# A change to a kernel

A Trainium2 kernel in Tile. Each change is traced through the code before it is run; then its result is given, and at the end why.

## The inputs

From the reference program:

~~~python
D_MODEL = 1024
BATCH = 1
SEQ = 1024
DEPTH = 1
CTX_LEN = 256
GRID_W = 64
ATTN_HEADS = 4
ATTN_HEAD_DIM = 64
ATTN_V_DIM = 2 * ATTN_HEAD_DIM
ATTN_QK_W = ATTN_HEADS * 2 * ATTN_HEAD_DIM
ATTN_V_W = ATTN_HEADS * ATTN_V_DIM
CONV_W = 512
CONV_K = 3
MIX_W = ATTN_V_W + CONV_W
PROJ_W = 2 * ATTN_QK_W + ATTN_V_W + 3 * CONV_W
Q_BLOCK = 128
ROPE_BASE = 10000.0
ROT_AXIS = ATTN_HEAD_DIM // 2
N_EXPERTS = 16
CAP_FACTOR = 2
D_EXPERT = 1024
EPS = 1e-6
kernel_name = "hybrid_diffattn_shortconv_ecmoe_dit"
_drawn_inputs = setup_inputs
def setup_inputs(seed: int = 0) -> dict:
    key = jax.random.key(seed)
    ks = jax.random.split(key, 24)
    f32 = jnp.float32
    nrm = lambda k, shape, s: jax.random.normal(k, shape, f32) * s
    gain = lambda k: 1.0 + 0.05 * jax.random.normal(k, (DEPTH, D_MODEL), f32)
    return {
        "x": nrm(ks[0], (BATCH, SEQ, D_MODEL), 1.0),
        "c": nrm(ks[1], (BATCH, D_MODEL), 1.0),
        "ctx": nrm(ks[2], (BATCH, CTX_LEN, D_MODEL), 1.0),
        "c_ctx": nrm(ks[3], (D_MODEL,), 1.0),
        "w_ada": nrm(ks[4], (DEPTH, D_MODEL, 6 * D_MODEL), 0.5 * D_MODEL ** -0.5),
        "b_ada": nrm(ks[5], (DEPTH, 6 * D_MODEL), 0.01),
        "norm_pre_mix": gain(ks[6]),
        "norm_post_mix": gain(ks[7]),
        "norm_pre_ffn": gain(ks[8]),
        "norm_post_ffn": gain(ks[9]),
        "w_in": nrm(ks[10], (DEPTH, D_MODEL, PROJ_W), D_MODEL ** -0.5),
        "conv_w": nrm(ks[11], (DEPTH, CONV_K, CONV_W), CONV_K ** -0.5),
        "lambda_q1": nrm(ks[12], (DEPTH, ATTN_HEAD_DIM), 0.1),
        "lambda_k1": nrm(ks[13], (DEPTH, ATTN_HEAD_DIM), 0.1),
        "lambda_q2": nrm(ks[14], (DEPTH, ATTN_HEAD_DIM), 0.1),
        "lambda_k2": nrm(ks[15], (DEPTH, ATTN_HEAD_DIM), 0.1),
        "subln_g": 1.0 + 0.05 * jax.random.normal(ks[16], (DEPTH, ATTN_V_DIM), f32),
        "w_out": nrm(ks[17], (DEPTH, MIX_W, D_MODEL), MIX_W ** -0.5),
        "w_router": nrm(ks[18], (DEPTH, D_MODEL, N_EXPERTS), D_MODEL ** -0.5),
        "w_gate": nrm(ks[19], (DEPTH, N_EXPERTS, D_MODEL, D_EXPERT), D_MODEL ** -0.5),
        "w_up": nrm(ks[20], (DEPTH, N_EXPERTS, D_MODEL, D_EXPERT), D_MODEL ** -0.5),
        "w_down": nrm(ks[21], (DEPTH, N_EXPERTS, D_EXPERT, D_MODEL), D_EXPERT ** -0.5),
    }
def setup_inputs(seed=0):
    import zlib
    import numpy as np
    out = dict(_drawn_inputs(seed))
    spreads = {}
    factors = {'norm_post_ffn': 3.813,
     'lambda_q1': 2.726,
     'lambda_q2': 8.0,
     'lambda_k2': 3.059,
     'subln_g': 3.413}
    for name, (base, spread) in spreads.items():
        noise = np.random.default_rng([zlib.crc32(name.encode()), seed]).standard_normal(out[name].shape)
        drawn = base * np.exp(spread * noise) if base else spread * noise
        out[name] = __import__('jax').numpy.asarray(drawn.astype(out[name].dtype))
    for name, factor in factors.items():
        out[name] = (out[name] * factor).astype(out[name].dtype)
    return out
~~~

## The kernel

This version passes the check below.

~~~python
import math
from contextlib import ExitStack
import numpy as np
import concourse.bass as bass
import concourse.tile as tile
from concourse import bacc, bass_isa, mybir
from concourse.bass_utils import run_bass_kernel_spmd
F32 = mybir.dt.float32
F32R = mybir.dt.float32r
BF = mybir.dt.bfloat16
I32 = mybir.dt.int32
AF = mybir.ActivationFunctionType
OP = mybir.AluOpType
AX = mybir.AxisListType
PSUM = bass.MemoryType.PSUM
DRAM = bass.MemoryType.DRAM
P = 128
D = 1024
T = 1024
NCTX = 256
NK = T + NCTX
H = 4
E = 16
CAP = 128
KT = 8
EPS = 1e-6
LAM_INIT = 0.8 - 0.6 * math.exp(-0.3 * 0)
SWAP = list(range(16, 32)) + list(range(16))
RAW = 6
KW = 4 * NK
NPA = 25
NPB = 14
NSP = 4
F0 = 24
FA = 6
FB = 4
def consts():
    f = np.float32
    inv = f(10000.0) ** (-np.arange(0, 32, 2, dtype=f) / f(32))
    t = np.arange(T)
    row = (t // 64).astype(f)
    col = (t % 64).astype(f)
    ar = row[:, None] * inv[None, :]
    ac = col[:, None] * inv[None, :]
    ang = np.concatenate([ar, ar, ac, ac], axis=-1).astype(np.float64)
    sign = np.where(np.arange(64) % 32 < 16, -1.0, 1.0)
    cos = np.tile(np.cos(ang).T, (2, 1)).astype(f)
    sin = np.tile((np.sin(ang) * sign).T, (2, 1)).astype(f)
    p = np.arange(P)
    import ml_dtypes
    bf = ml_dtypes.bfloat16
    tri = (p[:, None] < p[None, :]).astype(bf)
    tok = np.zeros((P, KT, 2), bf)
    tok[:, :, 0] = (np.arange(KT) * P)[None, :]
    tok[:, :, 1] = p[:, None]
    return {
        "rope": np.ascontiguousarray(np.stack([cos, sin], 1)),
        "ident": np.eye(P, dtype=f),
        "iota": np.tile(np.arange(P, dtype=f), (P, 1)),
        "tri": tri,
        "tok": tok,
    }
def prep(x, c, ctx, c_ctx, w_ada, b_ada, norm_pre_mix, norm_post_mix, norm_pre_ffn,
         norm_post_ffn, w_in, conv_w, lambda_q1, lambda_k1, lambda_q2, lambda_k2,
         subln_g, w_out, w_router, w_gate, w_up, w_down):
    a = np.asarray
    A = {}
    A["x"] = a(x)[0]
    A["ctx"] = a(ctx)[0]
    A["cv"] = np.stack([a(c)[0], a(c_ctx)]).reshape(2, KT, P).transpose(2, 1, 0)
    wa = a(w_ada)[0]
    A["wa1"] = wa[:, :2 * D].reshape(KT, P, 2 * D).transpose(1, 0, 2)
    A["wa2"] = wa[:, 2 * D:].reshape(KT, P, 4, D).transpose(2, 1, 0, 3)
    A["b2"] = np.tile(a(b_ada)[0, None, :2 * D], (2, 1))
    A["bF"] = a(b_ada)[0, :2 * D].reshape(2, KT, P).transpose(2, 1, 0)
    A["bR"] = a(b_ada)[0, 2 * D:].reshape(4, 1, D)
    A["npm"] = a(norm_pre_mix)[0].reshape(KT, P).T
    A["nrow"] = np.stack([a(norm_post_mix)[0], a(norm_pre_ffn)[0], a(norm_post_ffn)[0]]).reshape(3, 1, D)
    wi = a(w_in)[0]
    wb = wi.reshape(KT, P, 24, P).transpose(2, 1, 0, 3)
    A["wF"] = np.concatenate([wb[:8], wb[12:]], 0)
    A["wV"] = wi[:, 1024:1536].reshape(KT, P, 512).transpose(1, 0, 2)
    A["cw"] = a(conv_w)[0].reshape(3, 4, P).transpose(2, 1, 0)
    A["lam"] = np.concatenate([a(lambda_q1), a(lambda_q2), a(lambda_k1), a(lambda_k2)], 1)
    A["sg"] = a(subln_g)[0].reshape(P, 1)
    A["wO"] = a(w_out)[0].reshape(KT, P, D).transpose(1, 0, 2)
    A["wr"] = a(w_router)[0].reshape(KT, P, E).transpose(1, 0, 2)
    we = np.empty((E, 6, P, KT, 512), np.float32)
    g = a(w_gate)[0].reshape(E, KT, P, 2, 512).transpose(0, 3, 2, 1, 4)
    u = a(w_up)[0].reshape(E, KT, P, 2, 512).transpose(0, 3, 2, 1, 4)
    we[:, 0:4:2] = g
    we[:, 1:4:2] = u
    we[:, 4:6] = a(w_down)[0].reshape(E, 2, 4, P, D).transpose(0, 1, 3, 2, 4).reshape(E, 2, P, KT, 512)
    A["we"] = we
    A.update(consts())
    return {k: np.ascontiguousarray(v) for k, v in A.items()}
def build(tc, nc, I, out, dbg=None):
    V, S, G, PE, SY = nc.vector, nc.scalar, nc.gpsimd, nc.tensor, nc.sync
    dbg = dbg or {}
    EN = mybir.EngineType
    def f(ap):
        return ap.bitcast(F32)
    def split(hi, lo, src):
        S.activation(hi, src, AF.Copy)
        V.tensor_sub(lo, src, f(hi))
    def mm3(ps, wh, wl, mh, ml, first, last):
        PE.matmul(ps, wh, mh, start=first, stop=False)
        PE.matmul(ps, wh, ml, start=False, stop=False)
        PE.matmul(ps, wl, mh, start=False, stop=last)
    es = ExitStack()
    with es:
        es.enter_context(tc.manual_schedule(engines={EN.PE, EN.SP}))
        cp = es.enter_context(tc.tile_pool(name="cp", bufs=1))
        sm = es.enter_context(tc.tile_pool(name="sm", bufs=4))
        dr = es.enter_context(tc.tile_pool(name="dr", bufs=1, space=DRAM))
        pgA = es.enter_context(tc.tile_pool(name="pgA", bufs=NPA))
        psB = es.enter_context(tc.tile_pool(name="psB", bufs=3, space=PSUM))
        def pool(stack, name, bufs=1, **kw):
            return stack.enter_context(tc.tile_pool(name=name, bufs=bufs, reuse_waits="tile", **kw))
        def page(p, name, dt=F32, shape=(P, D)):
            return p.tile(list(shape), dt, name=name, tag="pg")
        def bank(shape, name):
            return psB.tile(list(shape), F32, name=name, tag="b")
        def rsqrt(ss, n, w=1):
            z = sm.tile([P, 5, w], F32, name=f"nz{w}")
            x, i, y, nh, t = (z[:, k, :] for k in range(5))
            i = i.bitcast(I32)
            V.tensor_scalar(x, ss, 1.0 / n, EPS, op0=OP.mult, op1=OP.add)
            V.tensor_scalar(i, x.bitcast(I32), 1, None, op0=OP.logical_shift_right)
            V.tensor_scalar(y.bitcast(I32), i, -1.0, float(0x5F3759DF), op0=OP.mult, op1=OP.add)
            V.tensor_scalar(nh, x, -0.5, None, op0=OP.mult)
            for _ in range(3):
                if w == 1:
                    V.scalar_tensor_tensor(t, y, nh[:, 0:1], y, op0=OP.mult, op1=OP.mult)
                else:
                    V.tensor_mul(t, y, y)
                    V.tensor_mul(t, t, nh)
                V.scalar_tensor_tensor(y, t, 1.5, y, op0=OP.add, op1=OP.mult)
            return y
        qS = [dr.tile([KT, P, 2, 2, P], F32, name=f"qS{h}") for h in range(H)]
        kS = [dr.tile([P, 2, NK], F32, name=f"kS{h}") for h in range(H)]
        vS = dr.tile([H, P, 2, 10, P], F32, name="vS")
        mS = dr.tile([KT, P, 2, KT, P], F32, name="mS")
        bS = dr.tile([4, 1, D], F32, name="bS")
        xnS = dr.tile([T, D], F32, name="xnS")
        ffS = dr.tile([T, D], F32, name="ffS")
        def const(n, shape, dt=F32, eng=SY):
            t = cp.tile(shape, dt, name=n)
            eng.dma_start(out=t, in_=I[n])
            return t
        cv = const("cv", [P, KT, 2])
        npm = const("npm", [P, KT])
        ident = const("ident", [P, P])
        ones = cp.tile([P, 1], F32, name="ones")
        V.memset(ones, 1.0)
        onesr = cp.tile([P, P], F32R, name="onesr")
        V.tensor_copy(out=onesr, in_=ones.to_broadcast([P, P]))
        onesb = cp.tile([P, P], BF, name="onesb")
        V.memset(onesb, 1.0)
        silu = cp.tile([P, KT, 2], F32, name="silu")
        sg_ = cp.tile([P, KT, 2], F32, name="sgm")
        S.activation(sg_, cv, AF.Exp, scale=-1.0)
        V.tensor_scalar(sg_, sg_, 1.0, None, op0=OP.add)
        V.reciprocal(sg_, sg_)
        V.tensor_mul(silu, cv, sg_)
        aF = cp.tile([P, KT, 2], F32, name="aF")
        shF = cp.tile([P, KT, 2], F32, name="shF")
        xh, xl = [], []
        eP = ExitStack()
        psA = pool(eP, "psA0", 5, space=PSUM)
        def acc(name="acc"):
            return psA.tile([P, 512], F32, name=name, tag="acc")
        e1 = ExitStack()
        xcp = pool(e1, "xcp")
        ch = [xcp.tile([P, NCTX], F32R, name=f"ch{k}") for k in range(KT)]
        cl = [xcp.tile([P, NCTX], F32R, name=f"cl{k}") for k in range(KT)]
        def wblock(cb):
            raw = page(pgA, "wraw", shape=(P, KT, P))
            SY.dma_start(out=raw, in_=I["wF"][cb])
            wh = page(pgA, "wh", F32R, (P, KT, P))
            wl = page(pgA, "wl", F32R, (P, KT, P))
            split(wh, wl, raw)
            return wh, wl
        e0 = ExitStack()
        wap = pool(e0, "wa", 3)
        xp = pool(e0, "xp")
        jp = pool(e0, "jp", 2)
        mrow = jp.tile([2, 2 * D], F32, name="mrow", bufs=1)
        SY.dma_start(out=mrow, in_=I["b2"])
        pm = [acc("pmod") for _ in range(4)]
        for kk in range(KT):
            w = wap.tile([P, 2 * D], F32, name="wa")
            SY.dma_start(out=w, in_=I["wa1"][:, kk, :])
            for q in range(4):
                PE.matmul(pm[q][0:2, :], silu[:, kk, :], w[:, q * 512:q * 512 + 512], start=(kk == 0),
                          stop=(kk == KT - 1))
        for q in range(4):
            sl = slice(q * 512, q * 512 + 512)
            V.tensor_add(mrow[:, sl], pm[q][0:2, :], mrow[:, sl])
        pmT = bank([P, 2, KT, 2], "pmT")
        for wh in range(2):
            for kt in range(KT):
                o = (wh * KT + kt) * P
                PE.transpose(out=pmT[:, wh, kt, :], in_=mrow[:, o:o + P], identity=ident[0:2, 0:2])
        V.tensor_copy(out=shF, in_=pmT[:, 0])
        V.scalar_tensor_tensor(aF, pmT[:, 1], 1.0, npm[:, :, None].to_broadcast([P, KT, 2]), op0=OP.add, op1=OP.mult)
        for kt in range(KT):
            xh.append(page(pgA, f"xh{kt}", F32R))
            xl.append(page(pgA, f"xl{kt}", F32R))
        xt = {}
        def load_x(grp):
            w = len(grp)
            ss = sm.tile([P, w], F32, name=f"ssx{w}")
            for j, i in enumerate(grp):
                xt[i] = xp.tile([P, D], F32, name=f"x{i}")
                src = I["x"][i * P:(i + 1) * P, :] if i < 8 else I["ctx"][(i - 8) * P:(i - 7) * P, :]
                SY.dma_start(out=xt[i], in_=src)
                junk = jp.tile([P, D], BF, name="junk")
                S.activation(junk, xt[i], AF.Square, accum_out=ss[:, j:j + 1])
            r = rsqrt(ss, D, w)
            for j, i in enumerate(grp):
                V.tensor_scalar(xt[i], xt[i], r[:, j:j + 1], None, op0=OP.mult)
        def xpose(i0, n, ci, hi, lo, kt):
            ps = bank([P, 512], "pT")
            for j in range(n):
                PE.transpose(out=ps[:, j * P:(j + 1) * P], in_=xt[i0 + j][:, kt * P:(kt + 1) * P], identity=ident)
            w = n * P
            full = jp.tile([P, 512], F32, name="full")
            S.activation(full[:, :w], ps[:, :w], AF.Identity, bias=shF[:, kt, ci:ci + 1], scale=aF[:, kt, ci:ci + 1])
            split(hi, lo, full[:, :w])
        def proj(ps, w, hf):
            sl = slice(hf * 512, hf * 512 + 512)
            for kt in range(KT):
                mm3(ps, w[0][:, kt, :], w[1][:, kt, :], xh[kt][:, sl], xl[kt][:, sl], kt == 0, kt == KT - 1)
        load_x((0, 1, 2, 3))
        wk = wblock(4)
        wq = wblock(0)
        load_x((4, 5, 6, 7))
        load_x((8, 9))
        for kt in range(KT):
            xpose(0, 4, 0, xh[kt][:, 0:512], xl[kt][:, 0:512], kt)
        a0 = [acc() for _ in range(5)]
        proj(a0[0], wk, 0)
        for kt in range(4):
            xpose(4, 4, 0, xh[kt][:, 512:1024], xl[kt][:, 512:1024], kt)
        proj(a0[2], wq, 0)
        for kt in range(4, 8):
            xpose(4, 4, 0, xh[kt][:, 512:1024], xl[kt][:, 512:1024], kt)
        proj(a0[1], wk, 1)
        for kt in range(KT):
            xpose(8, 2, 1, ch[kt], cl[kt], kt)
        proj(a0[3], wq, 1)
        for kt in range(KT):
            mm3(a0[4][:, :NCTX], wk[0][:, kt, :], wk[1][:, kt, :], ch[kt], cl[kt], kt == 0, kt == KT - 1)
        e0.close()
        ap = pool(e1, "a1", 2)
        cst = pool(e1, "ropec")
        vp = pool(e1, "wv", 9)
        acp = pool(e1, "acp")
        w5 = wblock(5)
        rope = cst.tile([P, 2, T], F32, name="rope")
        SY.dma_start(out=rope, in_=I["rope"])
        def put(src, hi, lo, scale=None):
            if scale is None:
                split(hi, lo, src)
            else:
                S.activation(hi, src, AF.Copy, scale=scale)
                V.scalar_tensor_tensor(lo, src, scale, f(hi), op0=OP.mult, op1=OP.subtract)
        def rot(ps, c0):
            t1 = ap.tile([P, 512], F32, name="t1")
            t2 = ap.tile([P, 512], F32, name="t2")
            V.tensor_mul(t1, ps, rope[:, 0, c0:c0 + 512])
            V.stream_shuffle(t2, ps, SWAP)
            V.tensor_mul(t2, t2, rope[:, 1, c0:c0 + 512])
            V.tensor_add(t1, t1, t2)
            return t1
        def hilo():
            return ap.tile([P, 512], F32R, name="hi"), ap.tile([P, 512], F32R, name="lo")
        def put_q(h, ps, c0):
            t1 = rot(ps, c0)
            hi, lo = hilo()
            put(t1, hi, lo, 0.125)
            t0 = c0 // P
            for m in range(2):
                a = slice(m * 64, m * 64 + 64)
                for r in range(2):
                    for j, x in enumerate((hi, lo)):
                        S.dma_start(out=qS[h][t0:t0 + 4, r * 64:r * 64 + 64, m, j, :].rearrange("t p e -> p t e"),
                                    in_=f(x[a, :]).rearrange("p (t e) -> p t e", e=P))
        def put_k(h, src, c0, n):
            hi, lo = hilo()
            put(src, hi[:, :n], lo[:, :n])
            for m in range(2):
                for j, x in enumerate((hi, lo)):
                    S.dma_start(out=kS[h][j * 64:j * 64 + 64, m, c0:c0 + n], in_=f(x[m * 64:m * 64 + 64, :n]))
        for hf in range(2):
            put_k(0, rot(a0[hf], hf * 512), NCTX + hf * 512, 512)
        put_k(0, a0[4][:, :NCTX], 0, NCTX)
        for hf in range(2):
            put_q(0, a0[2 + hf], hf * 512)
        bcw = {"G1": 0, "S2": None, "A2": 1, "G2": 2}
        def rows():
            for v, n in enumerate(("G1", "S2", "A2", "G2")):
                a = acp.tile([P, D], F32, name="rowacc")
                G.memset(a, 0.0)
                G.dma_start(out=a[0:1, :], in_=I["bR"][v])
                for k in range(KT):
                    w = acp.tile([P, D], F32, name="wa2", tag="w2", bufs=3)
                    G.dma_start(out=w, in_=I["wa2"][v, :, k, :])
                    V.scalar_tensor_tensor(a, w, silu[:, k, 0:1], a, op0=OP.mult, op1=OP.add)
                    yield
                row = acp.tile([P, D], F32, name="row")
                G.partition_all_reduce(row, a, P, bass_isa.ReduceOp.add)
                row = row[0:1, :]
                if n == "A2":
                    G.tensor_scalar(row, row, 1.0, None, op0=OP.add)
                if bcw[n] is not None:
                    nr = acp.tile([1, D], F32, name="nr", tag="w2", bufs=3)
                    G.dma_start(out=nr, in_=I["nrow"][bcw[n]])
                    G.tensor_mul(row, row, nr)
                G.dma_start(out=bS[v], in_=row)
        rowgen = rows()
        def block(cb, w=None):
            wh, wl = w or wblock(cb)
            for _ in range(3):
                next(rowgen, None)
            h = cb % 4
            for hf in range(2):
                ps = acc()
                c0 = hf * 512
                for kt in range(KT):
                    mm3(ps, wh[:, kt, :], wl[:, kt, :], xh[kt][:, c0:c0 + 512], xl[kt][:, c0:c0 + 512], kt == 0,
                        kt == KT - 1)
                if cb < 4:
                    put_q(h, ps, c0)
                else:
                    put_k(h, rot(ps, c0), NCTX + c0, 512)
            if cb >= 4:
                ps = acc()
                for kt in range(KT):
                    mm3(ps[:, :NCTX], wh[:, kt, :], wl[:, kt, :], ch[kt], cl[kt], kt == 0, kt == KT - 1)
                put_k(h, ps[:, :NCTX], 0, NCTX)
            for _ in range(3):
                next(rowgen, None)
        wvh, wvl = [], []
        for k in range(4):
            raw = vp.tile([P, 2, 512], F32, name="wvraw", tag="wv")
            SY.dma_start(out=raw, in_=I["wV"][:, 2 * k:2 * k + 2, :])
            a = vp.tile([P, 2, 512], F32R, name="wvh", tag="wv")
            b = vp.tile([P, 2, 512], F32R, name="wvl", tag="wv")
            split(a, b, raw)
            wvh += [a[:, 0, :], a[:, 1, :]]
            wvl += [b[:, 0, :], b[:, 1, :]]
        block(5, w5)
        late = {n: const(n, sh, dt, S) for n, sh, dt in (
            ("iota", [P, P], F32), ("tri", [P, P], BF), ("tok", [P, KT, 2], BF), ("cw", [P, 4, 3], F32),
            ("sg", [P, 1], F32), ("wr", [P, KT, E], F32))}
        lb = acp.tile([P, 256], F32, name="lb", tag="row")
        la = I["lam"]
        S.dma_start(out=lb, in_=bass.AP(tensor=la.tensor, offset=la.offset, ap=[[0, P], [1, 256]]))
        lp = acp.tile([P, 128], F32, name="lp", tag="w2", bufs=3)
        V.tensor_mul(lp, lb[:, 0:128], lb[:, 128:256])
        ls = cp.tile([P, 2], F32, name="ls")
        V.reduce_sum(ls, lp.rearrange("p (a b) -> p a b", a=2), axis=AX.X)
        S.activation(ls, ls, AF.Exp)
        neglam = cp.tile([P, 1], F32, name="neglam")
        V.tensor_sub(neglam, ls[:, 1:2], ls[:, 0:1])
        V.tensor_scalar(neglam, neglam, LAM_INIT, None, op0=OP.subtract)
        g08 = cp.tile([P, 1], F32, name="g08")
        V.tensor_scalar(g08, late["sg"], 1.0 - LAM_INIT, None, op0=OP.mult)
        for i in range(10):
            ps = acc()
            for kt in range(KT):
                mh, ml, c0 = (ch[kt], cl[kt], i * P) if i < 2 else (xh[kt], xl[kt], (i - 2) * P)
                mm3(ps, mh[:, c0:c0 + P], ml[:, c0:c0 + P], wvh[kt], wvl[kt], kt == 0, kt == KT - 1)
            hi, lo = hilo()
            split(hi, lo, ps)
            for j, t in enumerate((hi, lo)):
                S.dma_start(out=vS[:, :, j, i, :].rearrange("h p e -> p h e"),
                            in_=f(t).rearrange("p (h e) -> p h e", h=H))
            next(rowgen, None)
        for cb in (1, 6, 2, 7, 3):
            block(cb)
        for _ in rowgen:
            pass
        zero = acp.tile([P, D], F32, name="zero", tag="w2", bufs=3)
        G.memset(zero, 0.0)
        for t in range(KT):
            SY.dma_start(out=ffS[t * P:(t + 1) * P, :], in_=zero)
        e1.close()
        eP.close()
        e3 = ExitStack()
        ep = pool(e3, "ep")
        atp = pool(e3, "atp")
        op_ = pool(e3, "op", 2)
        stk = pool(e3, "stk", 2)
        vhp = pool(e3, "vhp", 2)
        qp_ = pool(e3, "qp", 3)
        cvp = pool(e3, "cvp")
        obp = pool(e3, "obp", 2)
        psS = pool(eP, "psS", 1, space=PSUM)
        def store(src, blk, c0):
            for o in range(0, src.shape[-1], 256):
                hi = op_.tile([P, 256], F32R, name="shi")
                lo = op_.tile([P, 256], F32R, name="slo")
                split(hi, lo, src[:, o:o + 256])
                t = (c0 + o) // P
                for j, x in enumerate((hi, lo)):
                    S.dma_start(out=mS[t:t + 2, :, j, blk, :].rearrange("t p e -> p t e"),
                                in_=f(x).rearrange("p (t e) -> p t e", t=2))
        def conv():
            for b in range(4):
                u = cvp.tile([P, T + 2], F32, name="u")
                V.memset(u[:, 0:1], 0.0)
                V.memset(u[:, T + 1:T + 2], 0.0)
                gc = page(pgA, "gc")
                for kind in range(3):
                    wh, wl = wblock((12, 16, 8)[kind] + b)
                    for hf in range(2):
                        c0 = hf * 512
                        sl = slice(c0, c0 + 512)
                        ps = bank([P, 512], "pf")
                        for kt in range(KT):
                            first, last = kt == 0, kt == KT - 1
                            PE.matmul(ps, wh[:, kt, :], xh[kt][:, sl], start=first, stop=False)
                            yield
                            PE.matmul(ps, wh[:, kt, :], xl[kt][:, sl], start=False, stop=False)
                            yield
                            PE.matmul(ps, wl[:, kt, :], xh[kt][:, sl], start=False, stop=last)
                            if not last:
                                yield
                        if kind == 0:
                            S.activation(gc[:, sl], ps, AF.Copy)
                        elif kind == 1:
                            V.tensor_mul(u[:, c0 + 1:c0 + 513], ps, gc[:, sl])
                            if hf == 1:
                                cw = late["cw"]
                                V.tensor_scalar(gc, u[:, 0:T], cw[:, b, 0:1], None, op0=OP.mult)
                                for k in (1, 2):
                                    V.scalar_tensor_tensor(gc, u[:, k:T + k], cw[:, b, k:k + 1], gc,
                                                           op0=OP.mult, op1=OP.add)
                        else:
                            V.tensor_mul(gc[:, sl], ps, gc[:, sl])
                            store(gc[:, sl], 4 + b, c0)
                        yield
        filler = conv()
        def fill(n):
            for _ in range(n):
                next(filler, None)
        def load_k(h):
            KK = stk.tile([P, 2, NK], F32R, name="KK")
            for m in range(2):
                G.dma_start(out=KK[:, m, :], in_=kS[h][:, m, :])
            return KK
        def load_q(h, qt):
            q = qp_.tile([P, 2, 2, P], F32R, name="q")
            G.dma_start(out=q, in_=qS[h][qt])
            return q
        def load_v(h):
            vv = vhp.tile([P, 2, 10, P], F32R, name="vv")
            G.dma_start(out=vv, in_=vS[h])
            return vv
        CH = (((0, 512), (512, 512), (1024, 256)), ((0, 256), (256, 512), (768, 512)))
        def scores(q, KK):
            ps = psS.tile([P, 2, NK], F32, name="ps")
            for m in range(2):
                for (k0, n) in CH[m]:
                    for j in range(2):
                        PE.matmul(ps[:, m, k0:k0 + n], q[:, m, j, :], KK[:, m, k0:k0 + n], start=(j == 0),
                                  stop=(j == 1))
            nm = sm.tile([P, 2], F32, name="nm")
            l = sm.tile([P, 2], F32, name="l")
            e0_ = ep.tile([P, NK], F32, name="e0", bufs=2)
            e1_ = ep.tile([P, NK], F32, name="e1")
            for m, e in enumerate((e0_, e1_)):
                V.tensor_reduce(out=nm[:, m:m + 1], in_=ps[:, m, :], axis=AX.X, op=OP.max, negate=True)
                S.activation(e, ps[:, m, :], AF.Exp, bias=nm[:, m:m + 1], accum_out=l[:, m:m + 1])
            r = sm.tile([P, 2], F32, name="r")
            V.reciprocal(r, l)
            s2 = sm.tile([P, 1], F32, name="s2")
            V.tensor_mul(s2, r[:, 1:2], neglam)
            S.activation(e0_, e0_, AF.Copy, scale=r[:, 0:1])
            V.scalar_tensor_tensor(e0_, e1_, s2[:, 0:1], e0_, op0=OP.mult, op1=OP.add)
            return e0_
        at = {}
        GRP = ((0, 4), (4, 4), (8, 2))
        def transp(e, qt, g):
            par = qt % 2
            k0, n = GRP[g]
            if par == 0:
                at[g] = (atp.tile([P, n, 2 * P], F32R, name=f"ath{g}"), atp.tile([P, n, 2 * P], F32R, name=f"atl{g}"))
            hi, lo = at[g]
            ps = bank([P, 4, P], "ptr")
            for j in range(n):
                PE.transpose(out=ps[:, j, :], in_=e[:, (k0 + j) * P:(k0 + j + 1) * P], identity=ident)
            sl = slice(par * P, par * P + P)
            split(hi[:, :, sl], lo[:, :, sl], ps[:, :n, :])
        def av(vv, h, qp):
            po = bank([P, 2 * P], "po")
            for g, (k0, n) in enumerate(GRP):
                hi, lo = at[g]
                for j in range(n):
                    k = k0 + j
                    mm3(po, vv[:, 0, k, :], vv[:, 1, k, :], hi[:, j, :], lo[:, j, :], k == 0, k == 9)
            if qp == 0 or h == H - 1:
                ob["o"] = obp.tile([P, T], F32, name="o")
                ob["ss"] = sm.tile([P, KT], F32, name="ss8")
                ob["q0"] = qp
            o, ss, q0 = ob["o"], ob["ss"], ob["q0"]
            c = 2 * (qp - q0)
            sl = slice(c * P, (c + 2) * P)
            sq = op_.tile([P, 2 * P], F32, name="sq")
            S.activation(o[:, sl], po, AF.Copy)
            S.activation(sq, po, AF.Square)
            last = qp == 3 or h == H - 1
            w = c + 2
            st = {}
            def norm1():
                px = bank([P, 2], "px")
                for j in range(2):
                    PE.matmul(px[:, j:j + 1], sq[:, j * P:j * P + P], ones[:, 0:1], start=True, stop=True)
                V.tensor_copy(out=ss[:, c:c + 2], in_=px)
                if last:
                    st["r"] = rsqrt(ss[:, 0:w], P, w)
            def norm2():
                for c0 in range(0, w, 4):
                    n = min(4, w - c0)
                    pr = bank([P, 4 * P], "pr")
                    for j in range(n):
                        PE.transpose(out=pr[:, j * P:j * P + P],
                                     in_=st["r"][:, c0 + j:c0 + j + 1].to_broadcast([P, P]), identity=ident)
                    s_ = slice(c0 * P, (c0 + n) * P)
                    V.scalar_tensor_tensor(o[:, s_], o[:, s_], g08[:, 0:1], pr[:, :n * P], op0=OP.mult, op1=OP.mult)
                    store(o[:, s_], h, (2 * q0 + c0) * P)
            return [norm1, norm2 if last else lambda: None]
        ob = {}
        seq = [(h, qt) for h in range(H) for qt in range(8)]
        KK = {0: load_k(0)}
        qq = [load_q(0, 0), load_q(0, 1)]
        VV = {0: load_v(0)}
        late_steps = []
        e_cur = scores(qq[0], KK[0])
        fill(F0)
        for i, (h, qt) in enumerate(seq):
            e = e_cur
            if i + 2 < len(seq):
                qq.append(load_q(*seq[i + 2]))
            if qt == 3 and h + 1 < H:
                KK[h + 1] = load_k(h + 1)
                VV[h + 1] = load_v(h + 1)
            if i + 1 < len(seq):
                e_cur = scores(qq[i + 1], KK[seq[i + 1][0]])
            steps = late_steps
            late_steps = []
            fill(FA)
            if steps:
                steps[0]()
            for g in range(3):
                transp(e, qt, g)
                fill(FB)
            if steps:
                steps[1]()
            if qt % 2:
                late_steps = av(VV[h], h, qt // 2)
        for s_ in late_steps:
            s_()
        for _ in filler:
            pass
        e3.close()
        eP.close()
        rp = pool(es, "rp")
        hp = pool(es, "hp", 9)
        e4 = ExitStack()
        pgB = pool(e4, "pgB", NPB)
        psO = pool(e4, "psO", 2, space=PSUM)
        woh, wol = [], []
        for kt in range(KT):
            raw = page(pgA, "woraw")
            SY.dma_start(out=raw, in_=I["wO"][:, kt, :])
            woh.append(page(pgA, "woh", F32R))
            wol.append(page(pgA, "wol", F32R))
            split(woh[-1], wol[-1], raw)
        bc = {}
        for v, n in enumerate(("G1", "S2", "A2", "G2")):
            bc[n] = page(hp if n == "G2" else pgB, "bc" + n)
            src = bS[v]
            SY.dma_start(out=bc[n], in_=bass.AP(tensor=src.tensor, offset=src.offset, ap=[[0, P], [1, D]]))
        hT = [None] * KT
        aff = rp.tile([P, KT, E], F32, name="aff")
        st = [dict() for _ in range(KT)]
        affT = page(pgB, "affT", shape=(E, T))
        def load_m(t):
            mm = [page(pgB, "mh", F32R, (P, KT, P)), page(pgB, "ml", F32R, (P, KT, P))]
            for j in range(2):
                G.dma_start(out=mm[j], in_=mS[t, :, j])
            xr = page(hp, "xr")
            SY.dma_start(out=xr, in_=I["x"][t * P:(t + 1) * P, :])
            st[t]["m"], st[t]["x"] = mm, xr
        def oproj(t, nh):
            if nh == 0:
                st[t]["ps"] = psO.tile([P, D], F32, name="po4")
            ps = st[t]["ps"]
            mh, ml = st[t]["m"]
            sl = slice(nh * 512, nh * 512 + 512)
            for kt in range(KT):
                mm3(ps[:, sl], mh[:, kt, :], ml[:, kt, :], woh[kt][:, sl], wol[kt][:, sl], kt == 0, kt == KT - 1)
        def post(t):
            ts = slice(t * P, t * P + P)
            ps = st[t]["ps"]
            m = page(pgB, "m4")
            ss = sm.tile([P, 1], F32, name="ss")
            S.activation(m, ps, AF.Square, accum_out=ss)
            r = rsqrt(ss, D)
            V.scalar_tensor_tensor(m, ps, r[:, 0:1], bc["G1"], op0=OP.mult, op1=OP.mult)
            hT[t] = st[t]["x"]
            V.tensor_add(hT[t], m, hT[t])
            ss = sm.tile([P, 1], F32, name="ss")
            S.activation(m, hT[t], AF.Square, accum_out=ss)
            r = rsqrt(ss, D)
            xn = page(pgB, "xn4")
            V.scalar_tensor_tensor(xn, hT[t], r[:, 0:1], bc["A2"], op0=OP.mult, op1=OP.mult)
            V.tensor_add(xn, xn, bc["S2"])
            S.dma_start(out=xnS[ts, :], in_=xn)
            if "xn" in dbg:
                S.dma_start(out=dbg["xn"][ts, :], in_=xn)
            st[t]["xn"] = xn
        def xtr(t):
            xT = page(pgB, "xT4", shape=(P, KT, P))
            for g in range(2):
                pp = bank([P, 4, P], "pt4")
                for j in range(4):
                    PE.transpose(out=pp[:, j, :], in_=st[t]["xn"][:, (4 * g + j) * P:(4 * g + j + 1) * P],
                                 identity=ident)
                S.activation(xT[:, 4 * g:4 * g + 4, :], pp, AF.Copy)
            st[t]["xT"] = xT
        def router(t):
            pl = bank([P, E], "pl")
            for kt in range(KT):
                PE.matmul(pl, st[t]["xT"][:, kt, :], late["wr"][:, kt, :], start=(kt == 0), stop=(kt == KT - 1))
            nm = sm.tile([P, 1], F32, name="rmx")
            V.tensor_reduce(out=nm, in_=pl, axis=AX.X, op=OP.max, negate=True)
            sx = sm.tile([P, 1], F32, name="rsx")
            ex = sm.tile([P, E], F32, name="rex")
            S.activation(ex, pl, AF.Exp, bias=nm[:, 0:1], accum_out=sx)
            V.reciprocal(sx, sx)
            V.tensor_scalar(aff[:, t, :], ex, sx[:, 0:1], None, op0=OP.mult)
        def afft(t):
            pq = bank([E, P], "pq")
            PE.transpose(out=pq, in_=aff[:, t, :], identity=ident)
            V.tensor_copy(out=affT[:, t * P:(t + 1) * P], in_=pq)
        load_m(0)
        load_m(1)
        for t in range(KT):
            oproj(t, 0)
            if t >= 2:
                router(t - 2)
            oproj(t, 1)
            post(t)
            if t + 2 < KT:
                load_m(t + 2)
            if t >= 1:
                xtr(t - 1)
            if t >= 2:
                afft(t - 2)
        router(KT - 2)
        afft(KT - 2)
        xtr(KT - 1)
        router(KT - 1)
        afft(KT - 1)
        if "aff" in dbg:
            S.dma_start(out=dbg["aff"].rearrange("(t p) e -> p t e", p=P), in_=aff)
        thr = rp.tile([P, E], F32, name="thr")
        pos = rp.tile([P, KT, E], F32, name="pos")
        tokb = rp.tile([P, KT, E, 5], BF, name="tokb")
        e5 = e4
        kp = pool(e5, "kp")
        m8 = kp.tile([E, 8], F32, name="m8")
        for r in range(CAP // 8):
            V.max(m8, affT)
            if r < CAP // 8 - 1:
                V.match_replace(out=affT, in_to_replace=m8, in_values=affT, imm_value=-1.0)
        pth = bank([P, E], "pth")
        PE.transpose(out=pth, in_=m8[:, 7:8].to_broadcast([E, P]), identity=ident[0:E, 0:E])
        V.tensor_copy(out=thr, in_=pth)
        thb = thr[:, None, :].to_broadcast([P, KT, E])
        ge = kp.tile([P, KT, 2, E], BF, name="ge")
        V.tensor_tensor(out=ge[:, :, 0, :], in0=aff, in1=thb, op=OP.is_gt)
        V.tensor_tensor(out=ge[:, :, 1, :], in0=aff, in1=thb, op=OP.is_equal)
        pp = bank([P, KT, 2 * E], "pp5")
        gf = ge.rearrange("p k a e -> p k (a e)")
        PE.matmul(pp, late["tri"], gf, start=True, stop=False)
        for j in range(KT - 1):
            n = KT - 1 - j
            PE.matmul(pp[:, j + 1:KT, :], onesb, gf[:, j:j + 1, :].to_broadcast([P, n, 2 * E]), start=False,
                      stop=(j == KT - 2))
        pn = bank([P, E], "pn5")
        for j in range(KT):
            PE.matmul(pn, onesb, ge[:, j, 0, :], start=(j == 0), stop=(j == KT - 1))
        ng = kp.tile([P, E], F32, name="ng")
        V.tensor_copy(out=ng, in_=pn)
        pc = kp.tile([P, KT, 2, E], F32, name="pc")
        V.tensor_copy(out=pc, in_=pp.rearrange("p k (a e) -> p k a e", a=2))
        BIG = 4096.0
        V.tensor_add(pc[:, :, 1, :], pc[:, :, 1, :], ng[:, None, :].to_broadcast([P, KT, E]))
        V.tensor_scalar(pc, pc, BIG, None, op0=OP.subtract)
        V.tensor_mul(pc, pc, ge)
        V.tensor_add(pos, pc[:, :, 0, :], pc[:, :, 1, :])
        V.tensor_scalar(pos, pos, BIG, None, op0=OP.add)
        V.tensor_copy(out=tokb[:, :, :, 0:2], in_=late["tok"][:, :, None, :].to_broadcast([P, KT, E, 2]))
        rest = kp.tile([P, KT, E], F32, name="rest")
        V.tensor_copy(out=tokb[:, :, :, 2], in_=aff)
        V.tensor_sub(rest, aff, tokb[:, :, :, 2])
        V.tensor_copy(out=tokb[:, :, :, 3], in_=rest)
        V.tensor_sub(rest, rest, tokb[:, :, :, 3])
        V.tensor_copy(out=tokb[:, :, :, 4], in_=rest)
        e5.close()
        e6 = ExitStack()
        x1 = pool(e6, "x1")
        spl = pool(e6, "spl", NSP)
        psE = pool(e6, "psE", 5, space=PSUM)
        def eacc(name):
            return psE.tile([P, 512], F32, name=name, tag="acc")
        def route(e):
            oh = x1.tile([P, KT, P], BF, name="oh")
            for j in range(KT):
                V.tensor_scalar(oh[:, j, :], late["iota"], pos[:, j, e:e + 1], None, op0=OP.is_equal)
            pi = bank([P, 5], "pi")
            for j in range(KT):
                PE.matmul(pi, oh[:, j, :], tokb[:, j, e, :], start=(j == 0), stop=(j == KT - 1))
            s = sm.tile([P, 5], F32, name="slot")
            V.tensor_copy(out=s, in_=pi)
            idx = sm.tile([P, 1], I32, name="idx")
            V.tensor_add(idx, s[:, 0:1], s[:, 1:2])
            g = sm.tile([P, 1], F32, name="g")
            V.tensor_add(g, s[:, 2:3], s[:, 3:4])
            V.tensor_add(g, g, s[:, 4:5])
            xs = x1.tile([P, D], F32, name="xs")
            G.indirect_dma_start(out=xs, out_offset=None, in_=xnS[:, :],
                                 in_offset=bass.IndirectOffsetOnAxis(ap=idx[:, :1], axis=0))
            return idx, g, xs, s
        def tsplit(src, k0, hi, lo):
            pp = bank([P, 4, P], "ptt")
            for j in range(4):
                PE.transpose(out=pp[:, j, :], in_=src[:, j * P:(j + 1) * P], identity=ident)
            split(hi[:, k0:k0 + 4, :], lo[:, k0:k0 + 4, :], pp)
        def chunk(e, c):
            r = []
            for q in range(4):
                raw = page(pgA, "raw", shape=(P, 2, 512))
                SY.dma_start(out=raw, in_=I["we"][e, c, :, 2 * q:2 * q + 2, :])
                hi = spl.tile([P, 2, 512], F32R, name="whi")
                lo = spl.tile([P, 2, 512], F32R, name="wlo")
                split(hi, lo, raw)
                r.append((hi, lo))
            return r
        def prod(ps, xh_, xl_, w):
            for kt in range(KT):
                hi, lo = w[kt // 2]
                mm3(ps, xh_[:, kt, :], xl_[:, kt, :], hi[:, kt % 2, :], lo[:, kt % 2, :], kt == 0, kt == KT - 1)
        def xsplit(xs):
            hi, lo = x1.tile([P, KT, P], F32R, name="xsh"), x1.tile([P, KT, P], F32R, name="xsl")
            for k in range(2):
                tsplit(xs[:, k * 512:k * 512 + 512], 4 * k, hi, lo)
            return hi, lo
        def glu(hg, hu):
            a = x1.tile([P, 512], F32, name="act", bufs=2)
            S.activation(a, hg, AF.Silu)
            V.tensor_mul(a, a, hu)
            return a
        cur = route(0)
        xh_, xl_ = xsplit(cur[2])
        for e in range(E):
            idx, g = cur[:2]
            ach, acl = x1.tile([P, KT, P], F32R, name="ach"), x1.tile([P, KT, P], F32R, name="acl")
            acts = []
            for fh in range(2):
                hg = eacc("hg")
                prod(hg, xh_, xl_, chunk(e, 2 * fh))
                if fh:
                    tsplit(acts[0], 0, ach, acl)
                elif e + 1 < E:
                    nxt = route(e + 1)
                hu = eacc("hu")
                prod(hu, xh_, xl_, chunk(e, 2 * fh + 1))
                acts.append(glu(hg, hu))
            if e + 1 < E:
                xh_, xl_ = xsplit(nxt[2])
            pys = [eacc("pyy") for _ in range(2)]
            for c in range(2):
                if c:
                    tsplit(acts[1], 4, ach, acl)
                w = chunk(e, 4 + c)
                for j in range(4):
                    hi, lo = w[j]
                    kt = 4 * c + j
                    for dh in range(2):
                        mm3(pys[dh], ach[:, kt, :], acl[:, kt, :], hi[:, dh, :], lo[:, dh, :], kt == 0, kt == KT - 1)
            if e + 1 < E:
                y = x1.tile([P, D], F32, name="y")
                for dh in range(2):
                    S.activation(y[:, dh * 512:dh * 512 + 512], pys[dh], AF.Copy, scale=g[:, 0:1])
                G.indirect_dma_start(out=ffS[:, :], out_offset=bass.IndirectOffsetOnAxis(ap=idx[:, :1], axis=0),
                                     in_=y, in_offset=None, compute_op=OP.add)
                cur = nxt
        fh_, fl_ = [], []
        for t in range(KT):
            raw = page(pgA, "ffr")
            SY.dma_start(out=raw, in_=ffS[t * P:(t + 1) * P, :])
            fh_.append(page(pgA, "ffh", F32R))
            fl_.append(page(pgA, "ffl", F32R))
            split(fh_[-1], fl_[-1], raw)
        identr = page(pgA, "identr", F32R, (P, P))
        V.tensor_copy(out=identr, in_=ident)
        yh, yl = page(pgA, "yh", F32R), page(pgA, "yl", F32R)
        for dh in range(2):
            sl = slice(dh * 512, dh * 512 + 512)
            S.activation(yh[:, sl], pys[dh], AF.Copy, scale=g[:, 0:1])
            V.scalar_tensor_tensor(yl[:, sl], pys[dh], g[:, 0:1], f(yh[:, sl]), op0=OP.mult, op1=OP.subtract)
        s = cur[3]
        oht = page(pgA, "oht", F32R, (P, KT, P))
        tt = sm.tile([P, KT], F32, name="tt")
        for t in range(KT):
            V.tensor_scalar(tt[:, t:t + 1], s[:, 0:1], s[:, 1:2], float(-t * P), op0=OP.add, op1=OP.add)
            V.tensor_scalar(oht[:, t, :], late["iota"], tt[:, t:t + 1], None, op0=OP.is_equal)
        e6.close()
        e7 = ExitStack()
        psF = pool(e7, "psF", 2, space=PSUM)
        for t in range(KT):
            ps = psF.tile([P, D], F32, name="pff")
            for dh in range(2):
                sl = slice(dh * 512, dh * 512 + 512)
                PE.matmul(ps[:, sl], identr, fh_[t][:, sl], start=True, stop=False)
                PE.matmul(ps[:, sl], identr, fl_[t][:, sl], start=False, stop=False)
                PE.matmul(ps[:, sl], oht[:, t, :], yh[:, sl], start=False, stop=False)
                PE.matmul(ps[:, sl], oht[:, t, :], yl[:, sl], start=False, stop=True)
            o = page(pgA, "o7")
            ss = sm.tile([P, 1], F32, name="ss")
            S.activation(o, ps, AF.Square, accum_out=ss)
            r = rsqrt(ss, D)
            V.scalar_tensor_tensor(o, ps, r[:, 0:1], bc["G2"], op0=OP.mult, op1=OP.mult)
            (G if t % 2 == 0 else V).tensor_add(o, o, hT[t])
            S.dma_start(out=out[t * P:(t + 1) * P, :], in_=o)
        e7.close()
def kernel(**inputs):
    A = prep(**inputs)
    nc = bacc.Bacc("TRN2", target_bir_lowering=False, num_devices=1)
    I = {k: nc.dram_tensor("in_" + k, v.shape, mybir.dt.from_np(v.dtype), kind="ExternalInput").ap()
         for k, v in A.items()}
    out = nc.dram_tensor("out_y", (T, D), F32, kind="ExternalOutput").ap()
    with tile.TileContext(nc) as tc:
        build(tc, nc, I, out)
    r = run_bass_kernel_spmd(nc, [{"in_" + k: v for k, v in A.items()}], core_ids=[0])
    return r.results[0]["out_y"].reshape(1, T, D)
~~~

## The check

Each version is built for the chip and then run in the instruction-level simulator with its race detector on. The run must end, and the outputs must be finite and agree with the reference within bounds. A version can fail by a data race, a semaphore race, a deadlock, NaN or inf, wrong values, a read of memory that it has not written, or a refusal by the build. The simulator fills memory that was never written with NaN and refuses most reads of bytes that still belong to an earlier tile. Tile gives a tile its slot at its first write; tiles of one tag take their slots in the order in which the code first writes them, while other ready work may be reordered; a deadlock over slots is found when the kernel is built.

## Change 1, to the kernel above

~~~diff
--- before.py
+++ after.py
@@ -28,11 +28,13 @@
 SWAP = list(range(16, 32)) + list(range(16))
 RAW = 6
 KW = 4 * NK
-NPA = 25
+NPA = 22
 NPB = 14
 NSP = 4
-F0 = 24
-FA = 6
+SKEW = 2
+F00 = 24
+F0 = 20
+FA = 5
 FB = 4
 def consts():
     f = np.float32
@@ -298,32 +300,8 @@
         put_k(0, a0[4][:, :NCTX], 0, NCTX)
         for hf in range(2):
             put_q(0, a0[2 + hf], hf * 512)
-        bcw = {"G1": 0, "S2": None, "A2": 1, "G2": 2}
-        def rows():
-            for v, n in enumerate(("G1", "S2", "A2", "G2")):
-                a = acp.tile([P, D], F32, name="rowacc")
-                G.memset(a, 0.0)
-                G.dma_start(out=a[0:1, :], in_=I["bR"][v])
-                for k in range(KT):
-                    w = acp.tile([P, D], F32, name="wa2", tag="w2", bufs=3)
-                    G.dma_start(out=w, in_=I["wa2"][v, :, k, :])
-                    V.scalar_tensor_tensor(a, w, silu[:, k, 0:1], a, op0=OP.mult, op1=OP.add)
-                    yield
-                row = acp.tile([P, D], F32, name="row")
-                G.partition_all_reduce(row, a, P, bass_isa.ReduceOp.add)
-                row = row[0:1, :]
-                if n == "A2":
-                    G.tensor_scalar(row, row, 1.0, None, op0=OP.add)
-                if bcw[n] is not None:
-                    nr = acp.tile([1, D], F32, name="nr", tag="w2", bufs=3)
-                    G.dma_start(out=nr, in_=I["nrow"][bcw[n]])
-                    G.tensor_mul(row, row, nr)
-                G.dma_start(out=bS[v], in_=row)
-        rowgen = rows()
         def block(cb, w=None):
             wh, wl = w or wblock(cb)
-            for _ in range(3):
-                next(rowgen, None)
             h = cb % 4
             for hf in range(2):
                 ps = acc()
@@ -340,8 +318,6 @@
                 for kt in range(KT):
                     mm3(ps[:, :NCTX], wh[:, kt, :], wl[:, kt, :], ch[kt], cl[kt], kt == 0, kt == KT - 1)
                 put_k(h, ps[:, :NCTX], 0, NCTX)
-            for _ in range(3):
-                next(rowgen, None)
         wvh, wvl = [], []
         for k in range(4):
             raw = vp.tile([P, 2, 512], F32, name="wvraw", tag="wv")
@@ -378,11 +354,8 @@
             for j, t in enumerate((hi, lo)):
                 S.dma_start(out=vS[:, :, j, i, :].rearrange("h p e -> p h e"),
                             in_=f(t).rearrange("p (h e) -> p h e", h=H))
-            next(rowgen, None)
         for cb in (1, 6, 2, 7, 3):
             block(cb)
-        for _ in rowgen:
-            pass
         zero = acp.tile([P, D], F32, name="zero", tag="w2", bufs=3)
         G.memset(zero, 0.0)
         for t in range(KT):
@@ -394,10 +367,11 @@
         atp = pool(e3, "atp")
         op_ = pool(e3, "op", 2)
         stk = pool(e3, "stk", 2)
-        vhp = pool(e3, "vhp", 2)
+        vhp = pool(e3, "vhp")
         qp_ = pool(e3, "qp", 3)
         cvp = pool(e3, "cvp")
-        obp = pool(e3, "obp", 2)
+        obp = pool(e3, "obp")
+        rwp = pool(e3, "rwp", 2)
         psS = pool(eP, "psS", 1, space=PSUM)
         def store(src, blk, c0):
             for o in range(0, src.shape[-1], 256):
@@ -443,6 +417,28 @@
                             V.tensor_mul(gc[:, sl], ps, gc[:, sl])
                             store(gc[:, sl], 4 + b, c0)
                         yield
+        bcw = {"G1": 0, "S2": None, "A2": 1, "G2": 2}
+        def rows():
+            for v, n in enumerate(("G1", "S2", "A2", "G2")):
+                a = rwp.tile([P, D], F32, name="rowacc", bufs=1)
+                G.memset(a, 0.0)
+                G.dma_start(out=a[0:1, :], in_=I["bR"][v])
+                for k in range(KT):
+                    w = rwp.tile([P, D], F32, name="wa2", tag="w2")
+                    SY.dma_start(out=w, in_=I["wa2"][v, :, k, :])
+                    V.scalar_tensor_tensor(a, w, silu[:, k, 0:1], a, op0=OP.mult, op1=OP.add)
+                    yield
+                row = rwp.tile([P, D], F32, name="row", tag="w2")
+                G.partition_all_reduce(row, a, P, bass_isa.ReduceOp.add)
+                row = row[0:1, :]
+                if n == "A2":
+                    G.tensor_scalar(row, row, 1.0, None, op0=OP.add)
+                if bcw[n] is not None:
+                    nr = rwp.tile([1, D], F32, name="nr", tag="w2")
+                    G.dma_start(out=nr, in_=I["nrow"][bcw[n]])
+                    G.tensor_mul(row, row, nr)
+                G.dma_start(out=bS[v], in_=row)
+        rowgen = rows()
         filler = conv()
         def fill(n):
             for _ in range(n):
@@ -454,7 +450,7 @@
             return KK
         def load_q(h, qt):
             q = qp_.tile([P, 2, 2, P], F32R, name="q")
-            G.dma_start(out=q, in_=qS[h][qt])
+            SY.dma_start(out=f(q), in_=qS[h][qt])
             return q
         def load_v(h):
             vv = vhp.tile([P, 2, 10, P], F32R, name="vv")
@@ -470,18 +466,20 @@
                                   stop=(j == 1))
             nm = sm.tile([P, 2], F32, name="nm")
             l = sm.tile([P, 2], F32, name="l")
-            e0_ = ep.tile([P, NK], F32, name="e0", bufs=2)
-            e1_ = ep.tile([P, NK], F32, name="e1")
+            e0_ = ep.tile([P, NK], F32, name="e0", bufs=SKEW + 1)
+            e1_ = ep.tile([P, NK], F32, name="e1", bufs=2)
             for m, e in enumerate((e0_, e1_)):
                 V.tensor_reduce(out=nm[:, m:m + 1], in_=ps[:, m, :], axis=AX.X, op=OP.max, negate=True)
                 S.activation(e, ps[:, m, :], AF.Exp, bias=nm[:, m:m + 1], accum_out=l[:, m:m + 1])
             r = sm.tile([P, 2], F32, name="r")
             V.reciprocal(r, l)
             s2 = sm.tile([P, 1], F32, name="s2")
-            V.tensor_mul(s2, r[:, 1:2], neglam)
-            S.activation(e0_, e0_, AF.Copy, scale=r[:, 0:1])
-            V.scalar_tensor_tensor(e0_, e1_, s2[:, 0:1], e0_, op0=OP.mult, op1=OP.add)
-            return e0_
+            V.tensor_scalar(s2, r[:, 1:2], l[:, 0:1], neglam[:, 0:1], op0=OP.mult, op1=OP.mult)
+            S.activation(e1_, e1_, AF.Copy, scale=s2[:, 0:1])
+            G.tensor_add(e0_, e0_, e1_)
+            dg = ep.tile([P, P], F32, name="dg", bufs=SKEW + 1)
+            V.tensor_scalar(dg, ident, r[:, 0:1], None, op0=OP.mult)
+            return e0_, dg
         at = {}
         GRP = ((0, 4), (4, 4), (8, 2))
         def transp(e, qt, g):
@@ -492,7 +490,7 @@
             hi, lo = at[g]
             ps = bank([P, 4, P], "ptr")
             for j in range(n):
-                PE.transpose(out=ps[:, j, :], in_=e[:, (k0 + j) * P:(k0 + j + 1) * P], identity=ident)
+                PE.matmul(ps[:, j, :], e[0][:, (k0 + j) * P:(k0 + j + 1) * P], e[1], start=True, stop=True)
             sl = slice(par * P, par * P + P)
             split(hi[:, :, sl], lo[:, :, sl], ps[:, :n, :])
         def av(vv, h, qp):
@@ -503,7 +501,7 @@
                     k = k0 + j
                     mm3(po, vv[:, 0, k, :], vv[:, 1, k, :], hi[:, j, :], lo[:, j, :], k == 0, k == 9)
             if qp == 0 or h == H - 1:
-                ob["o"] = obp.tile([P, T], F32, name="o")
+                ob["o"] = obp.tile([P, 2 * P], F32, name="o2", bufs=2) if h == H - 1 else obp.tile([P, T], F32, name="o")
                 ob["ss"] = sm.tile([P, KT], F32, name="ss8")
                 ob["q0"] = qp
             o, ss, q0 = ob["o"], ob["ss"], ob["q0"]
@@ -539,29 +537,38 @@
         qq = [load_q(0, 0), load_q(0, 1)]
         VV = {0: load_v(0)}
         late_steps = []
-        e_cur = scores(qq[0], KK[0])
-        fill(F0)
-        for i, (h, qt) in enumerate(seq):
-            e = e_cur
+        es_ = []
+        def issue(i):
+            h, qt = seq[i]
+            es_.append(scores(qq[i], KK[h]))
             if i + 2 < len(seq):
                 qq.append(load_q(*seq[i + 2]))
-            if qt == 3 and h + 1 < H:
+            if qt == 4 and h + 1 < H:
                 KK[h + 1] = load_k(h + 1)
-                VV[h + 1] = load_v(h + 1)
-            if i + 1 < len(seq):
-                e_cur = scores(qq[i + 1], KK[seq[i + 1][0]])
+        fill(F00)
+        for i in range(SKEW):
+            issue(i)
+            fill(F0)
+        for i, (h, qt) in enumerate(seq):
+            if i + SKEW < len(seq):
+                issue(i + SKEW)
             steps = late_steps
             late_steps = []
             fill(FA)
             if steps:
                 steps[0]()
             for g in range(3):
-                transp(e, qt, g)
+                transp(es_[i], qt, g)
                 fill(FB)
             if steps:
                 steps[1]()
             if qt % 2:
                 late_steps = av(VV[h], h, qt // 2)
+                if qt == 7 and h + 1 < H:
+                    VV[h + 1] = load_v(h + 1)
+            next(rowgen, None)
+        for _ in rowgen:
+            pass
         for s_ in late_steps:
             s_()
         for _ in filler:
~~~

### Trace

1. The diff in order:
 - Constants: `NPA` 25→22 (tag `pg`, 4 KiB pages); `SKEW=2`, `F00=24`, `F0=20`, `FA=5`.
 - `rows()` and its `next(rowgen)` calls leave the projection phase.
 - `vhp` goes 2→1 and `obp` 2→1; new pool `rwp` (`rowacc` 1, `w2` 2).
 - `rows()` reappears in the attention phase, with `wa2` loaded on `SY`.
 - `load_q` moves from `G` to `SY` and writes through `f(q)`.
 - `scores`: `e0` 3 slots, `e1` 2, new `dg` 3; the normalising arithmetic changes and it returns a pair.
 - `transp`: transposes become matmuls against `dg`.
 - `av`: `o2` for the last head.
 - The loop gains `issue(i)`, two units ahead; the K prefetch moves to `qt == 4`, the V load to after `av` at `qt == 7`.

2. Are 22 pages enough in projection? First writes run raw/wh/wl for `wk`, raw/wh/wl for `wq`, then 16 xh/xl pages: 6 + 16 = 22, an exact fit. `wblock(5)` next needs three. Its raw can take `wk`'s raw page and its wh `wq`'s raw page, both dead after their `split`. Its wl needs a page from `wk` or `wq`, whose last matmuls, `proj(a0[3], wq, 1)` and the `a0[4]` loop, precede it in the code. PE is in code order and those matmuls need only the first 22 pages. No cycle here.

3. Conv pages: 16 x pages leave 6. Kind 0 takes raw, wh, wl; then `gc`; then kind 1 takes three. With kind 0's raw free, wh0, wl0, gc, raw1, wh1, wl1 is 6. At block b+1: gc_b, wh2, wl2 and three for kind 0 is 6; the new `gc` takes the dead raw. Each wait is on an earlier use in the code, because the generator calls `wblock` only after the previous kind's matmuls have been issued.

4. Later pages: `woh`/`wol` 16 plus a raw fit 22. In the tail, 16 `ffh`/`ffl` + `identr` + `yh` + `yl` + `oht` = 20, raws already dead, leaving two for `o7`; each later turn frees two ff pages. MoE raws rotate one page at a time. Fits.

5. Space in the attention phase, bytes per partition. Saved: pgA 3·4096 = 12288; vhp 2·10·128·4 = 10240; obp 8192 − (4096 + 2·1024) = 2048. Sum 24576. Added: rwp 4096 + 8192 = 12288; ep from 15360 to 25600 plus dg 3·512 = 1536, so 11776. Sum 24064. The net is 512 bytes less than the passing version. Projection shrinks in pgA and acp; later phases shrink in pgA. Space closes.

6. Row arithmetic on new slots. The generator yields 4·8 = 32 times and the loop has 32 trips; the final `for _ in rowgen` runs the last reduction. For v=0, w0..w7 alternate two slots, `row` takes w6's, `nr` takes w7's, and the next vector's w0 takes `nr`'s after the `G.tensor_mul`. Can SP, stalled at that w0 load, starve something the row chain needs? The chain needs `a`, produced by loads earlier on SP, plus `nr` and `bR` loaded by `G`. Nothing later on SP feeds it. `rowacc` has one slot, whose next memset waits for the all-reduce, also earlier. All four `bS` rows are written before `e3.close()` and read afterwards into `bc`. A removed `rowgen` name would be a fault if `block` or the V loop still used it; those calls are gone. `lb`, `lp` and `zero` still have their own tags in `acp`.

7. Query load. `qS` is float32 DRAM written from `f(x)`, where x was rounded to F32R by `put`. The Trainium skill's DMA page says a float32r destination always casts, and casting is for the GpSimd queue only. `out=f(q)` makes both sides float32, so the SP queue is legal and the bytes are the already rounded values. Does `scores` see them under its own name? `q[:, m, j, :]` covers the same bytes, a bitcast as with `f(hi)` elsewhere. One open point: the writer is now a float32 write while the matmul reads F32R, and elsewhere F32R matmul operands are written as F32R. Whether the builder demands a rounding producer is not on the printed lines; the skill does not say. It stays a residual risk, not a finding.

8. Query slots: three. `qq` starts with q0, q1; `issue(0)` loads q2, `issue(1)` loads q3 into q0's slot after `scores(0)`. At i=10, `issue(12)` uses q12, appended by `issue(10)`, and loads q14 over q11. Last: `issue(31)` at i=29 loads nothing. Indices close.

9. K and V. `issue` of (h,4) happens at iteration (h,2) and loads K of h+1 into the slot of h−1, whose last scores were at `issue(h-1,7)`. `issue(h+1,0)` runs at (h,6), after that load. `VV[h+1]` is written after `av(VV[h], h, 3)` and first read at (h+1,1). One slot suffices; the load merely waits for the PE.

10. Scores algebra. Before: e0·r0 + e1·r1·neglam. Now s2 = r1·l0·neglam and e0 + e1·s2, later scaled by r0 = 1/l0; the same product. `V.tensor_scalar` takes two pointer scalars, `l[:, 0:1]` and `neglam[:, 0:1]`, both float32 and so of the same dtype, as the Vector page requires. Magnitudes: l0 lies between 1 and 1280, so no overflow arises. `G.tensor_add` touches `e0_` and `e1_`, both SBUF, so the ban on PSUM for GpSimd is met. The in-place S copy on `e1_` follows its Exp by tracked dependence.

11. Skewed slots. At trip i, units i, i+1 and i+2 are live: three `e0` and three `dg`. `issue(i+2)` reuses those of i−1, whose `transp` ended the prior trip. `e1` dies at the G add, so two slots suffice. `psS` is 2·1280·4 = 10240 bytes, five banks, plus psB's three: eight. The single `psS` slot frees once Exp and max of the previous unit finish, which need no later PE work.

12. `transp`: lhsT is `e[0]` [query 128, key 128], rhs is diag(r0); lhsT.T @ rhs[k,q] = e[q,k]·r0[q]. Orientation equals the old transpose. Both operands are float32, and `ps` is a float32 bank. Four matmuls with `start=True` share a bank: each clears bits over the whole bank but not data, and none accumulates, so earlier columns survive. For g=2 only two columns are written and `ps[:, :2, :]` is read. Off-diagonal zeros multiply finite e values, so no NaN forms.

13. `o` with one slot. The late norm of head h−1 runs at (h,0), and `av(h,0)` first writes the next `o` at (h,1), so its store is earlier in code. For the last head each pair has a [P,256] `o2`, c=0, w=2, and the store offset is (2·q0)·128, the correct tokens. Two slots cover the pair in late steps and the next one. Closures keep local `o`, `ss`, `q0`.

14. Fill count: conv yields 4·3·2·24 = 576; scheduled 24 + 40 + 32·(5+12) = 608, and leftovers are drained anyway.

15. Weighing: no slot cycle, no unwritten read, no value change and no growth in space was found. The riskiest new access is `SY.dma_start(out=f(q), ...)` feeding F32R matmuls; its bytes are rounded by `S.activation(hi, src, AF.Copy, scale=scale)` and the matching `lo` write, and its dtypes are equal on both sides. The forecast is a pass, with a build refusal over that operand as the main alternative.

Verdict before the run: it passes the check (chance of passing: 75 in 100).

### Result

The version passed the check.

## Why change 1 passed

A near version produced NaN or inf:

~~~text
NonfiniteError: bS_81 has 131072 nan elements, 100%
~~~

From that version to this one:

~~~diff
--- before.py
+++ after.py
@@ -451,5 +451,5 @@
         def load_q(h, qt):
             q = qp_.tile([P, 2, 2, P], F32R, name="q")
-            G.dma_start(out=q, in_=qS[h][qt])
+            SY.dma_start(out=f(q), in_=qS[h][qt])
             return q
         def load_v(h):
@@ -568,4 +568,6 @@
                     VV[h + 1] = load_v(h + 1)
             next(rowgen, None)
+        for _ in rowgen:
+            pass
         for s_ in late_steps:
             s_()
~~~

The easiest place to break is the end of the moved generator. `rows()` yields once per `k`, 4·8 = 32 times, and the loop makes 32 trips with `next(rowgen, None)`. The 32nd call therefore stops at the yield of the last vector, `G2`, with `k` = 7. Its `partition_all_reduce`, the `nr` product and `G.dma_start(out=bS[v], in_=row)` lie after that yield. Only the added `for _ in rowgen:` / `pass` issues them, and it stands before `e3.close()` and so before `bc["G2"]` is read.

The near version lacks that drain. Rows 0 to 2 of `bS` are written when the next vector's first `next` arrives; row 3 never is. The load into `bc[n]` repeats one row over 128 partitions, 128·1024 = 131072 elements, which is the message's count, at 100%. The name `bS_81` and the simulator's NaN fill fit an unwritten DRAM row; the message does not give the row, but the code leaves only `G2`. The other differing line, in `load_q`, does not touch `bS`.

The rule is Python's generator semantics, read from the code: code after a final yield needs one more `next`.

The trace in hindsight. The forecast was right. Step 6 decided it: 32 yields, 32 trips, and "the final `for _ in rowgen` runs the last reduction", which is just what the near version omits. No step that bears on the result is false; step 6 is inexact in giving `lb`, `lp` and `zero` their own tags, since `lp` and `zero` share the tag `w2`, which has three slots. Recounted: space 24576 saved against 24064 added, fills 64 + 544 = 608 against 576 yields, five `psS` banks plus three. Step 15 ranked the `f(q)` load above the drain as the riskiest access, although the near run failed at the missing drain. Step 7 left open whether the builder wants a rounding producer for `q`; that rested on unseen builder behaviour, and the pass settles it for this build and simulator. A chip run is not run.

To carry over. When a generator that issues instructions is moved into a loop with one `next` per trip, count its yields against the trips, and check that something resumes it past the last yield before its final output is read.
